# A change to a kernel

A Trainium2 kernel in raw Bass. Each change is traced through the code before it is run; then its result is given, and at the end why.

## The inputs

From the reference program:

~~~python
D_MODEL = 1024
BATCH = 1
SEQ = 1024
DEPTH = 2
GRID_W = 64
CTX_LEN = 256
N_MIXERS = 3
N_MOD = 6
EPS = 1e-6
F32 = jnp.float32
GLA_HEADS = 4
GLA_DK = D_MODEL // 2
GLA_DV = D_MODEL
GLA_HK = GLA_DK // GLA_HEADS
GLA_HV = GLA_DV // GLA_HEADS
GLA_GATE_RANK = 16
GLA_TAU = 16.0
GLA_CHUNK = 64
GLA_IN = 2 * GLA_DK + 2 * GLA_DV
MLA_HEADS = 8
MLA_NOPE = 128
MLA_ROPE = 64
MLA_QK = MLA_NOPE + MLA_ROPE
MLA_V = 128
MLA_Q_RANK = 256
MLA_KV_RANK = 128
MLA_IN = MLA_Q_RANK + MLA_KV_RANK + MLA_ROPE
MLA_QBLOCK = 128
ROPE_THETA = 10000.0
SSM_INNER = 2 * D_MODEL
SSM_HEADDIM = 64
SSM_HEADS = SSM_INNER // SSM_HEADDIM
SSM_STATE = 128
SSM_GROUPS = 4
SSM_CONV = 3
SSM_CHUNK = 64
SSM_BC = SSM_GROUPS * SSM_STATE
SSM_XBC = SSM_INNER + 2 * SSM_BC
SSM_IN = SSM_INNER + SSM_XBC + 2 * SSM_HEADS
FFN_HIDDEN = 2816
FFN_CONV = 3
N_GLA = len(range(0, DEPTH, N_MIXERS))
N_MLA = len(range(1, DEPTH, N_MIXERS))
N_SSM = len(range(2, DEPTH, N_MIXERS))
~~~

The reference program's inputs, by name, type and shape:

~~~text
x: float32 [1, 1024, 1024]
c: float32 [1, 1024]
ctx: float32 [1, 256, 1024]
c_ctx: float32 [1024]
ada_w: float32 [2, 1024, 6144]
ada_b: float32 [2, 6144]
norm_mix_w: float32 [2, 1024]
norm_ffn_w: float32 [2, 1024]
ffn_w_up: float32 [2, 1024, 5632]
ffn_conv_w: float32 [2, 3, 5632]
ffn_conv_b: float32 [2, 5632]
ffn_w_down: float32 [2, 2816, 1024]
gla_w_in: float32 [1, 1024, 3072]
gla_w_g1: float32 [1, 2, 1024, 16]
gla_w_g2: float32 [1, 2, 16, 512]
gla_b_g: float32 [1, 2, 512]
gla_norm_w: float32 [1, 256]
gla_w_out: float32 [1, 1024, 1024]
mla_w_in: float32 [1, 1024, 448]
mla_q_a_norm: float32 [1, 256]
mla_w_uq: float32 [1, 256, 1536]
mla_kv_a_norm: float32 [1, 128]
mla_w_ukv: float32 [1, 128, 2048]
mla_q_norm: float32 [1, 192]
mla_k_norm: float32 [1, 192]
mla_w_out: float32 [1, 1024, 1024]
ssm_w_in: float32 [0, 1024, 5184]
ssm_conv_w: float32 [0, 3, 3072]
ssm_conv_b: float32 [0, 3072]
ssm_dt_bias: float32 [0, 2, 32]
ssm_a_log: float32 [0, 2, 32]
ssm_d: float32 [0, 32]
ssm_norm_w: float32 [0, 2048]
ssm_w_out: float32 [0, 2048, 1024]
~~~

## The kernel

This version passes the check below. Parts that the changes do not touch are left out, as marked.

~~~python
import itertools
from contextlib import ExitStack, contextmanager
import numpy as np
import concourse.bass as bass
from concourse import mybir
F32 = mybir.dt.float32
F32R = mybir.dt.float32r
ACT = mybir.ActivationFunctionType
ALU = mybir.AluOpType
AX = mybir.AxisListType
P = 128
D = 1024
KD = D // P
CTX, SEQ = 256, 1024
# ... lines 15 to 17 left out
BANK = 512
KB = 1024
GH, GDK, GDV = 4, 128, 256
# ... lines 21 to 37 left out
BOTH_SEQ = ((0, CTX, 1), (CTX, T, 0))
# ... lines 39 to 43 left out
class Chip:
# ... lines 45 to 48 left out
        self.psf = self.ps[:, :, :].rearrange("p b n -> p (b n)")
        self.total = self.at("squares_total", 218, [P, T])
    def at(self, name, kb, shape, dt=F32):
        self.n += 1
        return self.nc.alloc_sbuf_tensor_at(f"{name}_{self.n}", shape, dt, offset=int(kb * KB))
    def sem(self, name):
        self.n += 1
        self.stage_sems.append(self.nc.alloc_semaphore(name=f"{name}_{self.n}"))
        return self.stage_sems[-1]
# ... lines 58 to 64 left out
    def sems(self, *names):
        return [self.sem(n) for n in names]
class Modulation:
    FIRST, REST0 = 16, 32
    def __init__(self, c, adaw_d):
        self.c, self.adaw_d = c, adaw_d
        c.mod = c.at("mod", 17, [P, 96, 2])
        c.normw = c.at("normw", 17.75, [P, 4, KD])
        c.ones = c.at("ones", 18, [P, P])
        c.ident = c.at("ident", 18.5, [P, P])
        c.eps = c.at("eps", 19, [P, 1])
        c.q_scale = c.at("q_scale", 20.5, [P, 2 * GH])
        self.cond = c.at("cond", 91, [P, 2, D])
        self.bias = c.at("adab", 99, [P, 96])
# ... lines 79 to 98 stand in the diff
                act.dma_start(x[:, k, :], x_d[:, k, :]).then_inc(x_in[k], 16)
                if k == 0:
# ... lines 101 to 124 stand in the diff
        w_in = [c.sem(f"adaw_ring{s}") for s in range(slots)]
        mod_set = c.sem("mod_set")
        ends = list(itertools.accumulate(len(conds(n)) for n in blocks))
        def load(sp, tile):
            if tile == 0 and opened is not None:
                sp.wait_ge(*opened)
            for i in range(tile * len(blocks) // tiles, (tile + 1) * len(blocks) // tiles):
                if i >= slots:
                    sp.wait_ge(mod_set, ends[i - slots])
                sp.dma_start(raw[:, i % slots, :], self.adaw_d[blocks[i]]).then_inc(w_in[i % slots], 16)
        @block.vector
        def _(dve):
            done = 0
            for i, n in enumerate(blocks):
                dve.wait_ge(w_in[i % slots], 16 * (i // slots + 1))
                for j in conds(n):
                    if done:
                        dve.wait_ge(mod_set, done)
                    self.dot(dve, raw[:, i % slots, :], n, j, junk).then_inc(mod_set, 1)
# ... lines 144 to 150 stand in the diff
    wide = c.at("wide", kb, [P, 3, T])
    summing = total is None
    if summing:
        total = c.at("total", kb + 20, [P, T])
    rstd = c.at("rstd", kb + 25, [P, T])
    gain = c.at("gain", 20.75, [P, KD, 2])
    gain_set, squared, added, summed, logged, rstd_set, scaled, hi_set, low_first, lo_set = c.sems(
        "gain_set", "squared", "added", "summed", "logged", "rstd_set", "scaled", "hi_set", "low_first",
        "lo_set")
    ns = len(seqs)
    base = layer * 48 + which * 24
    groups = ALL if first == 0 else LATENT
    pad = lead(groups)
    latent_rstd = c.psf[:, 6 * BANK:6 * BANK + SEQ]
# ... lines 165 to 167 left out
    def _(act):
        act.preload_act_table_set("natural_log_exp_and_others")
        for k in range(KD if summing else 0):
            if k >= 2:
                act.wait_ge(added, k - 1)
            if x_in is not None:
                act.wait_ge(x_in[k], 16)
# ... lines 175 to 177 left out
        else:
            act.wait_ge(added, KD)
            act.wait_ge(eps_set, 3)
        act.activation(total[:, span], c.psf[:, pad:pad + n], ACT.Ln, scale=1.0 / D,
                       bias=c.eps[:, :]).then_inc(logged, 1)
        act.wait_ge(logged, 1)
        if first < CTX:
            act.activation(rstd[:, first:CTX], total[:, first:CTX], ACT.Exp, scale=-0.5).then_inc(rstd_set, 1)
        act.activation(latent_rstd, total[:, CTX:T], ACT.Exp, scale=-0.5).then_inc(rstd_set, 1)
        act.wait_ge(gain_set, 1)
        for k in range(KD):
            for q, (a, b, j) in enumerate(seqs):
                act.wait_ge(scaled, ns * k + q + 1)
                act.activation(h_hi[:, k, a:b], wide[:, k % 3, a:b], ACT.Identity,
                               bias=c.mod[:, base + k, j:j + 1]).then_inc(hi_set, 1)
    @block.vector
    def _(dve):
        nj = len(seqs)
        dve.scalar_tensor_tensor(gain[:, :, 0:nj], c.mod[:, base + 8:base + 16, 0:nj], 1.0,
                                 c.normw[:, 2 * layer + which, :].unsqueeze(2).broadcast_to([P, KD, nj]),
                                 ALU.add, ALU.mult).then_inc(gain_set, 1)
        for k in range(KD if summing and x_in is None else 0):
# ... lines 200 to 202 left out
            else:
                dve.wait_ge(added, k)
                dve.tensor_tensor(total[:, span], total[:, span], wide[:, k % 2, span],
                                  ALU.add).then_inc(added, 1)
# ... lines 207 to 214 left out
        dve.wait_ge(rstd_set, 2 if first < CTX else 1)
        dve.wait_ge(gain_set, 1)
        scale(0)
        for k in range(KD):
            if k + 1 < KD:
                scale(k + 1)
            for q, (a, b, j) in enumerate(seqs):
                dve.wait_ge(hi_set, ns * k + q + 1)
                low = dve.scalar_tensor_tensor(h_lo[:, k, a:b], wide[:, k % 3, a:b], c.mod[:, base + k, j:j + 1],
                                               h_hi[:, k, a:b].bitcast(F32), ALU.add, ALU.subtract)
                low.then_inc(lo_set if q == ns - 1 else low_first, 1)
    @block.tensor
    def _(pe):
        if x_in is not None:
            pe.wait_ge(consts_in, 48)
            for k in range(KD):
                pe.wait_ge(squared, k + 1)
                for t, m in groups:
# ... lines 233 to 238 stand in the diff
        for t, m in groups:
            mm = pe.matmul(c.psf[:, pad + t - first:pad + t - first + m], c.ones[:, :], total[:, t:t + m],
                           start=True, stop=True)
        mm.then_inc(summed, 1)
    return lo_set
def weight_tiles(c, kb, kt):
    return (c.at("w_raw", kb, [P, 2, kt, P]), c.at("w_hi", kb + kt, [P, 2, kt, P], F32R),
            c.at("w_lo", kb + 2 * kt, [P, 2, kt, P], F32R))
def place_weights(c, block, w_d, kb, kt, freed):
    raw, w_hi, w_lo = weight_tiles(c, kb, kt)
    w_in, hi_set, split = c.sems("placed_in", "placed_hi_set", "placed_split")
    @block.sync
    def _(sp):
        sp.wait_ge(*freed)
        sp.dma_start(raw[:, :, :, :], w_d[0:2].rearrange("s p k n -> p s k n")).then_inc(w_in, 16)
    @block.gpsimd
    def _(pool):
        pool.wait_ge(w_in, 16)
        for s in range(2):
            pool.tensor_scalar(w_hi[:, s, :, :], raw[:, s, :, :], 1.0, 1.0, ALU.mult, ALU.mult
                               ).then_inc(hi_set, 1)
            pool.wait_ge(hi_set, s + 1)
# ... lines 261 to 266 stand in the diff
    have = 0 if placed is None else 1
    hi_set, split, done, read, squared, summed = c.sems(
        "w_hi_set", "w_split", "tile_done", "tile_read", "squared", "squares_added")
    copied = [c.sem(f"copied{s}") for s in range(2)]
    spilled = c.sem("spilled")
    span = slice(groups[0][0], T)
    w_in = [c.sem(f"w_in{s}") for s in range(2)]
    n, pad = sum(m for _, m in groups), lead(groups)
    @block.sync
# ... lines 276 to 283 stand in the diff
            return
        with sp.Fori(have, tiles // 2, 1) as i:
            for s in range(2):
                sp.wait_ge(split, i * 2 + s + 1)
                sp.dma_start(raw[:, s, :, :], w_d[i * 2 + s]).then_inc(w_in[s], 16)
        if beside is not None and on == "scalar":
            sp.dma_start(*beside).then_inc(copied[0], 16)
            sp.wait_ge(copied[0], 16)
    @block.gpsimd
    def _(pool):
        pool.sem_inc(split, 2 + 2 * have)
        with pool.Fori(have, tiles // 2, 1) as i:
            for s in range(2):
                pool.wait_ge(w_in[s], (i + (1 - have)) * 16)
                pool.wait_ge(done, i * 2 + s + 1)
                pool.nop(nofuse=True)
                pool.tensor_scalar(w_hi[:, s, :, :], raw[:, s, :, :], 1.0, 1.0, ALU.mult,
                                   ALU.mult).then_inc(hi_set, 1)
                pool.wait_ge(hi_set, i * 2 + (s + 1 - 2 * have))
                pool.tensor_tensor(w_lo[:, s, :, :], raw[:, s, :, :],
                                   w_hi[:, s, :, :].bitcast(F32), ALU.subtract).then_inc(split, 1)
    @block.tensor
    def _(pe):
        pe.sem_inc(done, 2)
        def product(s, k, at, t, m):
            for a, b in split_passes(w_hi, w_lo, x_hi, x_lo):
                mm = pe.matmul(c.psf[:, at:at + m], a[:, s, k, :], b[:, k, t:t + m],
                               start=(k == 0 and a is w_hi and b is x_hi), stop=(k == kt - 1 and a is w_lo))
            return mm
        if ready is not None:
            pe.wait_ge(split, 4)
            for k in range(kt):
                pe.wait_ge(ready, k + 1)
                for s in range(2):
                    for t, m in groups:
                        mm = product(s, k, 3 * s * BANK + pad + t - groups[0][0], t, m)
                    if k == kt - 1:
                        mm.then_inc(done, 1)
        if tokens is not None:
            turn, finished, value = tokens
            def share(g, work):
                t, m = groups[g]
                for s, k in work:
                    mm = product(s, k, 3 * s * BANK + pad + t, t, m)
                    if g == len(groups) - 1 and k == kt - 1:
                        mm.then_inc(done, 1)
            work = [(s, k) for s in range(2) for k in range(kt)]
            for n in range(groups[0][1] // P):
                turn(pe, n)
            pe.wait_ge(split, 4)
# ... lines 334 to 343 left out
        with pe.Fori(0 if ready is None and tokens is None else 1, tiles // 2, 1) as i:
            for s in range(2):
                pe.wait_ge(split, i * 2 + s + 3)
# ... lines 347 to 351 left out
    if beside is not None and on == "vector":
        @block.scalar
        def _(act):
# ... lines 355 to 359 left out
            if squares is not None:
# ... lines 361 to 371 left out
                if spill is not None:
                    act.wait_ge(spilled, 16 * tiles)
    @engine_of(block, on)
    def _(eng):
        eng.sem_inc(read, 2)
        def tile(i, s):
# ... lines 378 to 380 left out
            evacuate(eng, i * 2 + s, c.psf[:, 3 * s * BANK + pad:3 * s * BANK + pad + n]).then_inc(read, 1)
# ... lines 382 to 385 left out
        else:
            _, sq, total = squares
            def add(m, slot):
# ... lines 389 to 406 left out
def low_rank_weights(c, block, wg1_d, kb):
    raw = c.at("wg1", kb, [P, KD, 64])
    w_hi = c.at("wg1_hi", kb + 2, [P, KD, 64], F32R)
    w_lo = c.at("wg1_lo", kb + 4, [P, KD, 64], F32R)
    w_in, hi_set, split = c.sems("wg1_in", "wg1_hi_set", "wg1_split")
    @block.scalar
    def _(act):
        act.dma_start(raw[:, :, :], wg1_d).then_inc(w_in, 16)
    @block.gpsimd
    def _(pool):
        pool.wait_ge(w_in, 16)
        pool.tensor_scalar(w_hi[:, :, :], raw[:, :, :], 1.0, 1.0, ALU.mult, ALU.mult).then_inc(hi_set, 1)
        pool.wait_ge(hi_set, 1)
        pool.tensor_tensor(w_lo[:, :, :], raw[:, :, :], w_hi[:, :, :].bitcast(F32),
                           ALU.subtract).then_inc(split, 1)
    return w_hi, w_lo, split
def gla_low_rank(c, block, weights, h_hi, h_lo, g1, psum_read):
    w_hi, w_lo, split = weights
    pad = lead(ALL)
    done, ones_set, read = c.sems("g1_done", "g1_ones", "g1_read")
    @block.gpsimd
    def _(pool):
        pool.memset(g1[:, :], 1.0).then_inc(ones_set, 1)
    @block.tensor
    def _(pe):
        pe.wait_ge(split, 1)
        pe.wait_ge(*psum_read)
        for t, m in ALL:
            for k in range(KD):
                for a, b in split_passes(w_hi, w_lo, h_hi, h_lo):
                    mm = pe.matmul(c.psf[0:64, pad + t:pad + t + m], a[:, k, :], b[:, k, t:t + m],
                                   start=(k == 0 and a is w_hi and b is h_hi),
                                   stop=(k == KD - 1 and a is w_lo))
        mm.then_inc(done, 1)
    @block.scalar
    def _(act):
        act.wait_ge(done, 1)
        act.wait_ge(ones_set, 1)
        for q in (0, 32):
            act.activation(g1[q:q + RANK, :], c.psf[q:q + RANK, pad:pad + T], ACT.Copy).then_inc(read, 1)
def first_value_weights(c, block, wvr_d, w_read, ring_read):
    W = 256
    raw = c.at("wvr_raw", 61, [P, 2, KD, W])
    w_hi = c.at("wvr_hi", 181, [P, 2, KD, W], F32R)
    w_lo = c.at("wvr_lo", 197, [P, 2, KD, W], F32R)
    w_in, hi_set, split = c.sems("wvr0_in", "wvr0_hi_set", "wvr0_split")
    @block.sync
    def _(sp):
        sp.wait_ge(*w_read)
        sp.dma_start(raw[:, 0, :, :], wvr_d[0]).then_inc(w_in, 16)
    @block.gpsimd
    def _(pool):
        pool.wait_ge(w_in, 16)
        pool.wait_ge(*ring_read)
        pool.tensor_scalar(w_hi[:, 0, :, :], raw[:, 0, :, :], 1.0, 1.0, ALU.mult, ALU.mult).then_inc(hi_set, 1)
        pool.wait_ge(hi_set, 1)
        pool.tensor_tensor(w_lo[:, 0, :, :], raw[:, 0, :, :], w_hi[:, 0, :, :].bitcast(F32),
                           ALU.subtract).then_inc(split, 1)
# ... lines 465 to 476 left out
def gla_values(c, wvr_d, vr_d, h_hi, h_lo, modulate, weights, gates, g1, w2_d, tree_d):
    nc, W, RING = c.nc, 256, 5
    tiles = 2 * D // W
    raw, w_hi, w_lo = weights
    out = c.at("vr_out", 218, [P, RING, W])
    hi_set, split, done, read, small, tree_set = c.sems("wvr_hi_set", "wvr_split", "vr_done", "vr_read", "w2_in",
                                                        "tree_set")
    w_in = [c.sem(f"wvr_in{s}") for s in range(2)]
    stored = [c.sem(f"vr_stored{q}") for q in range(RING)]
    g1_copied, gate_done, gate_read, neg_set, exp_set, log_set, lg_set, lgh_set, lg_split = c.sems(
        "g1_copied", "gate_done", "gate_read", "neg_set", "exp_set", "log_set", "lg_set", "lgh_set", "lg_split")
    tree_in = c.sem("tree_in")
# ... lines 489 to 492 left out
    with c.stage() as block:
        load_more, modulated = modulate.later(block, range(48, 96), lambda n: (0, 1) if n < 64 else (0,), 3, 77,
                                              c.psf[:, 6 * BANK:8 * BANK], tiles)
        @block.sync
        def _(sp):
            for m in range(tiles):
                if m:
                    sp.wait_ge(split, m + 1)
                    sp.dma_start(raw[:, m % 2, :, :], wvr_d[m]).then_inc(w_in[m % 2], 16)
                load_more(sp, m)
            sp.wait_ge(split, tiles + 2)
            sp.wait_ge(*modulated)
            sp.dma_start(gates.tree_raw[:, :], tree_d).then_inc(tree_in, 16)
            sp.wait_ge(done, free(tiles - 2, NT))
            sp.dma_start(gates.w2[:, :], w2_d).then_inc(small, 16)
        @block.gpsimd
        def _(pool):
            pool.sem_inc(split, 3)
            for m in range(1, tiles):
                s = m % 2
                pool.wait_ge(w_in[s], (m + 1) // 2 * 16)
                pool.wait_ge(done, m * NT + 1)
                pool.nop(nofuse=True)
                pool.tensor_scalar(w_hi[:, s, :, :], raw[:, s, :, :], 1.0, 1.0, ALU.mult,
                                   ALU.mult).then_inc(hi_set, 1)
                pool.wait_ge(hi_set, m)
                pool.tensor_tensor(w_lo[:, s, :, :], raw[:, s, :, :],
                                   w_hi[:, s, :, :].bitcast(F32), ALU.subtract).then_inc(split, 1)
            pool.wait_ge(tree_in, 16)
            pool.tensor_scalar(gates.tree[:, :, :], gates.tree_raw[:, :].rearrange("p (a b) -> p a b", a=2),
                               1.0, 1.0, ALU.mult, ALU.mult).then_inc(tree_set, 1)
        @block.tensor
        def _(pe):
            def tokens(i, s, t):
# ... lines 527 to 556 left out
        def _(act):
# ... lines 558 to 560 left out
            def tokens(i, u, function):
# ... lines 562 to 602 left out
        def _(dve):
            for d in range(2):
                dve.wait_ge(gate_read, d + 1)
                if d:
                    dve.wait_ge(lg_split, d)
                dve.scalar_tensor_tensor(gates.lg[:, :], gates.x[:, :], -1.0, gates.x[:, :], ALU.mult, ALU.min
                                         ).then_inc(neg_set, 1)
                dve.wait_ge(log_set, d + 1)
                dve.scalar_tensor_tensor(gates.lg[:, :], gates.x[:, :], 0.0, gates.lg[:, :], ALU.min,
                                         ALU.subtract).then_inc(lg_set, 1)
                dve.wait_ge(lgh_set, d + 1)
                dve.tensor_tensor(gates.lg_lo[:, d, :], gates.lg[:, :], gates.lg_hi[:, d, :].bitcast(F32),
                                  ALU.subtract).then_inc(lg_split, 1)
# ... lines 616 to 659 left out
        def _(sp):
            sp.dma_start(mask[:, :, :], mask_d).then_inc(mask_in, 16)
            for at, sem in ((slice(0, 2), v_first), (slice(2, NT), v_rest)):
                sp.dma_start(v[:, at, :], vr_d[at, :, 0:D].rearrange("t p n -> p t n")).then_inc(sem, 16)
            sp.dma_start(w2[:, :], w2_d).then_inc(w2_in, 16)
        @block.gpsimd
        def _(pool):
            def body(pool, s, chunk, nxt, prev, fresh, prev_fresh):
                for u in range(U):
                    d, h = divmod(u, GH)
                    pool.wait_ge(e_set, s * U + (u + 1))
                    pool.wait_ge(turned, s * U + (u + 1))
                    for lo, hi in zip(PARTS, PARTS[1:]):
                        pool.tensor_tensor(
                            kd[u % 2][:, lo * P:hi * P].rearrange("p (b t) -> p b t", t=P),
                            e[:, u % 2, (LEVEL + lo) * P:(LEVEL + hi) * P].rearrange("p (b t) -> p b t", t=P),
                            qk[:, GH + h, bass.ds(chunk[d] * P, P)].unsqueeze(1).broadcast_to([P, hi - lo, P]),
                            ALU.mult).then_inc(k_set, 1)
            steps(pool, body)
# ... lines 679 to 925 left out
def gla_finish(c, block, o, y_hi, y_lo, gnorm_d, vr_d):
# ... lines 927 to 930 left out
    junk = c.at("squares", 103, [P, GH, GDV])
    r = c.at("r", 151, [P, 2, D])
    y = c.at("y", 159, [P, 2, D])
    small, squared, logged, rs_set, normed, gated, turned, hi_set, lo_set = c.sems(
        "small", "squared", "logged", "rs_set", "normed", "gated", "y_turned", "y_hi_set", "y_lo_set")
    r_in = [c.sem(f"r_in{s}") for s in range(2)]
    def tiles(eng, ahead, behind):
# ... lines 938 to 947 left out
    def _(sp):
        sp.dma_start(gnorm[:, :], gnorm_d.broadcast_to([P, GDV])).then_inc(small, 16)
    @block.scalar
    def _(act):
        act.preload_act_table_set("natural_log_exp_and_others")
        act.sem_inc(squared, GH)
        def sums(i, s):
# ... lines 955 to 1014 left out
HK = KD // 2
PAIRS = FT // 2
RING = 3
# ... lines 1018 to 1029 left out
def block_ffn(c, block, layer, resid, first, seqs, wup_d, conv_d, wdn_d, blocks_d, spill_d, out_d, squares):
# ... lines 1031 to 1049 left out
    raw = c.at("up_raw", 181, [P, 2, KD, P])
    s1, s2 = c.at("w_sum1", 189, [P, HK, P]), c.at("w_sum2", 191, [P, HK, P])
    w_hi = [c.at(f"w_hi{q}", 193 + 4 * q, [P, HK, P], F32R) for q in range(RING)]
    w_lo = [c.at(f"w_lo{q}", 195 + 4 * q, [P, HK, P], F32R) for q in range(RING)]
# ... lines 1054 to 1088 left out
        at = V0 if half else G0
# ... lines 1090 to 1106 left out
    def down_steps(eng, q, body, head, after=None):
# ... lines 1108 to 1233 left out
    def _(pool):
# ... lines 1235 to 1240 left out
        def split(f, s, pos, count, source):
# ... lines 1242 to 1319 left out
    def _(pe):
        for at, m in pieces(V0, n):
# ... lines 1322 to 1379 left out
        def ready(s):
# ... lines 1381 to 1418 left out
    def _(act):
# ... lines 1420 to 1440 left out
        def centre(f, half):
            act.activation(y[:, half, :], u(half), ACT.Identity,
                           scale=cw[:, bass.ds(f * 8 + (half * 4 + 1), 1)],
                           bias=cw[:, bass.ds(f * 8 + (half * 4 + 3), 1)]).then_inc(centred, 1)
# ... lines 1445 to 1500 left out
        ready = (None, None, s3_set, None, s2_set, s1_set, s4_set)
# ... lines 1502 to 1566 left out
    def _(dve):
# ... lines 1568 to 1572 left out
        if ns > 1:
            dve.tensor_tensor(shift_ctx[:, :, :], c.mod[:, base:base + KD, 1:2], c.mod[:, base:base + KD, 0:1],
                              ALU.subtract).then_inc(gain_set, 1)
# ... lines 1576 to 1584 left out
        def low_part(pos, k, source, bias):
# ... lines 1586 to 1588 left out
            if bias is None:
                dve.tensor_tensor(x_lo[name][:, k, :], source[:, k, :], hi, ALU.subtract).then_inc(x_split, 1)
# ... lines 1591 to 1599 left out
        def first_gate(f):
            dve.wait_ge(moved, f * 3 + 1)
            dve.wait_ge(product_done, f * 7 + (2 + RING))
            dve.tensor_tensor(slot(G0), slot(G0), ua[:, :], ALU.add).then_inc(mixed, 1)
        def second_gate(f):
            dve.wait_ge(moved, f * 3 + 3)
            dve.tensor_tensor(slot(G0 + W), slot(G0 + W), ua[:, :], ALU.add).then_inc(mixed, 1)
        def second_value(f, part):
# ... lines 1608 to 1613 left out
            dve.tensor_tensor(ub[:, at:at + m], here, ub[:, at:at + m], ALU.add).then_inc(mixed, 1)
            dve.wait_ge(mixed, f * sums_n + (3 + 2 * part))
            dve.tensor_tensor(here, here, ua[:, at:at + m], ALU.add).then_inc(mixed, 1)
        def first_value(f):
            dve.wait_ge(product_done, f * 7 + (7 + RING))
            dve.wait_ge(mixed, f * sums_n + (sums_n - 1))
            dve.tensor_tensor(slot(V0), slot(V0), ub[:, :], ALU.add).then_inc(mixed, 1)
# ... lines 1621 to 1652 left out
        def taps(f, half):
            dve.wait_ge(centred, f * 2 + (half + 1))
            for a, b, _ in seqs:
                a, b = a - first, b - first
                dve.scalar_tensor_tensor(
                    y[:, half, a + 1:b], u(half)[:, a:b - 1], cw[:, bass.ds(f * 8 + half * 4, 1)],
                    y[:, half, a + 1:b], ALU.mult, ALU.add).then_inc(tap, 1)
            dve.wait_ge(tap, f * tap_n + ns * (half + 1))
            behind = cw[:, bass.ds(f * 8 + (half * 4 + 2), 1)]
            if half == 0:
                for a, b, _ in seqs:
                    a, b = a - first, b - first
                    dve.scalar_tensor_tensor(y[:, 0, a:b - 1], u(0)[:, a + 1:b], behind, y[:, 0, a:b - 1],
                                             ALU.mult, ALU.add).then_inc(gate_read, 1)
            else:
                dve.scalar_tensor_tensor(late[:, 0:n - 1], late[:, 1:n], behind, y[:, 1, 0:n - 1],
                                         ALU.mult, ALU.add).then_inc(tap, 1)
# ... lines 1670 to 1677 left out
        def join(f, parity, pair):
            dve.wait_ge(kept, f + 1)
            if parity == 0:
                dve.wait_ge(block_out[3], pair * 16 + 16)
                dve.tensor_tensor(t1[:, :], late[:, W:n], even[:, 0:W], ALU.subtract).then_inc(joined, 1)
            else:
                dve.wait_ge(block_out[2], pair * 16 + 16)
                dve.wait_ge(joined, pair * 4 + 5)
                dve.tensor_tensor(t2[:, :], late[:, W:n], t1[:, :], ALU.subtract).then_inc(joined, 1)
                dve.wait_ge(block_out[5], pair * 16 + 16)
                dve.tensor_tensor(t3[:, :], late[:, W:n], even[:, W:n], ALU.subtract).then_inc(joined, 1)
                dve.wait_ge(block_out[6], pair * 16 + 16)
                dve.wait_ge(joined, pair * 4 + 6)
                dve.tensor_tensor(t4[:, :], late[:, 0:W], t2[:, :], ALU.subtract).then_inc(joined, 1)
# ... lines 1692 to 1713 left out
        def add(q, m):
# ... lines 1715 to 1743 left out
        def total_up(q):
            col = int(TO[q][-1][1]) - 1
            for m in range(HK):
# ... lines 1747 to 1752 left out
                dve.tensor_tensor(c.total[:, at:at + W], c.total[:, at:at + W], sq[:, m, :], ALU.add
                                  ).then_inc(totalled, 1)
        for q in range(1, 7):
            down_steps(dve, q, low_step, 2, {0: adds, 1: total_up} if squares and q > 3 else {0: adds})
        adds(6)
        if squares:
            total_up(6)
def load_store(c, pairs):
    done = c.sem("copied")
    with c.stage() as block:
        @block.sync
        def _(sp):
            for dst, src in pairs:
                sp.dma_start(dst, src).then_inc(done, 16)
            sp.wait_ge(done, 16 * len(pairs))
def gla_layer(c, a, x0):
    h_hi = c.at("h0_hi", 101, [P, KD, T], F32R)
    h_lo = c.at("h0_lo", 141, [P, KD, T], F32R)
    qk = c.at("qk", 21, [P, 2 * GH, T])
    g1 = c.at("g1", 213, [64, T])
    def keep(act, m, ps):
        return act.activation(qk[:, bass.ds(m, 1), :], ps.unsqueeze(1), ACT.Copy,
# ... lines 1775 to 1787 stand in the diff
    gla_values(c, a["wvr"], a["vr"], h_hi, h_lo, modulate, weights, gates, g1, a["w2"], a["tree"])
    v = c.at("v", 71, [P, NT, D])
    o = c.at("o", 111, [P, NT, D])
    gla_scan(c, qk, v, o, g1, gates, a["mask"], a["w2"], a["vr"])
    y_hi = c.at("y_hi", 21, [P, KD, T], F32R)
    y_lo = c.at("y_lo", 61, [P, KD, T], F32R)
    resid = c.at("resid", 141, [P, KD, T])
    with c.stage() as block:
        tokens = gla_finish(c, block, o, y_hi, y_lo, a["gnorm"], a["vr"])
        add_projection(c, block, a["wgo"], y_hi, y_lo, resid, ALL, BOTH_SEQ, 0, 181, (resid[:, :, :], a["xT"]),
                       c.total, tokens=tokens, spill=a["spill0"])
    return resid
def add_projection(c, block, w_d, y_hi, y_lo, resid, groups, seqs, layer, kb, load, total, ready=None,
                   tokens=None, placed=None, spill=None):
    first = groups[0][0]
    added = c.sem("resid_added")
    sq = c.at("resid_sq", kb + 3 * KD, [P, 2, T])
    def evacuate(dve, m, ps):
        for a, b, j in seqs:
            r = resid[:, bass.ds(m, 1), a:b]
            last = dve.scalar_tensor_tensor(
                r, ps[:, a - first:b - first].unsqueeze(1),
# ... lines 1810 to 1813 left out
    project(c, block, w_d, KD, KD, y_hi, y_lo, groups, kb, evacuate, on="vector", beside=load,
            squares=(resid, sq, total), ready=ready, tokens=tokens, placed=placed, spill=spill)
def block_layer(c, a, layer, resid, first, seqs, out_d=None):
# ... lines 1817 to 1820 left out
def mla_constants(c, block, a):
# ... lines 1822 to 1824 left out
    consts_in = c.sem("consts_in")
    @block.sync
    def _(sp):
        pairs = ((qa[:, :], a["qa"]), (kva[:, :], a["kva"]), (norms[:, 0:2], a["qn"]), (norms[:, 2:4], a["kn"]),
                 (half[:, :], a["eye"][2]), (fold[:, :], a["eye"][3]), (rope[:, :], a["rope"]))
        for dst, src in pairs:
            sp.dma_start(dst, src).then_inc(consts_in, 16)
        sp.wait_ge(consts_in, 16 * len(pairs))
    return qa, kva, norms, half, fold, rope
def mla_latents(c, block, raw, cq_hi, cq_lo, ckv, ckv_hi, ckv_lo, k_pe, pe_sq, consts):
# ... lines 1835 to 1841 left out
    squared, summed, logged, rstd_set, full_set, hi_set, lo_set, rotated, folded, copied = c.sems(
# ... lines 1843 to 1847 left out
    def _(act):
        for j in range(4):
            act.activation(sq[:, j, :], raw[:, j, :], ACT.Square).then_inc(squared, 1)
        for n, (at, width) in enumerate(((A, Q_RANK), (B, P))):
            act.wait_ge(summed, n + 1)
            act.activation(total[:, n, :], c.psf[:, at:at + T], ACT.Ln, scale=1.0 / width,
                           bias=c.eps[:, :]).then_inc(logged, 1)
        for n in range(2):
            act.wait_ge(logged, n + 1)
            act.activation(rstd[:, n, :], total[:, n, :], ACT.Exp, scale=-0.5).then_inc(rstd_set, 1)
        act.wait_ge(summed, 3)
        act.activation(pe_sq[:, :], c.psf[:, A:A + T], ACT.Copy).then_inc(copied, 1)
        act.wait_ge(folded, 1)
        act.activation(k_pe[:, :], c.psf[:, B:B + T], ACT.Copy).then_inc(copied, 1)
    @block.tensor
    def _(pe):
        def total_of(at, w, tiles):
            for t, m in KEYS:
                for j in tiles:
                    mm = pe.matmul(c.psf[:, at + t:at + t + m], w[:, :], sq[:, j, t:t + m],
                                   start=(j == tiles[0]), stop=(j == tiles[-1]))
            mm.then_inc(summed, 1)
        pe.wait_ge(squared, 4)
        total_of(A, c.ones, (0, 1))
        total_of(B, c.ones, (2,))
        pe.wait_ge(logged, 1)
        total_of(A, half, (3,))
        pe.wait_ge(logged, 2)
        pe.wait_ge(rotated, 1)
        for t, m in KEYS:
            mm = pe.matmul(c.psf[:, B + t:B + t + m], fold[:, :], turn[:, t:t + m], start=True, stop=True)
        mm.then_inc(folded, 1)
    @block.vector
    def _(dve):
        dve.scalar_tensor_tensor(turn[:, :], raw[:, 3, :], norms[:, 3:4], rope[:, :], ALU.mult, ALU.mult
                                 ).then_inc(rotated, 1)
        dve.wait_ge(rstd_set, 1)
        for j in range(2):
            dve.scalar_tensor_tensor(full[:, j, lat], raw[:, j, lat], qa[:, j:j + 1], rstd[:, 0, lat],
                                     ALU.mult, ALU.mult).then_inc(full_set, 1)
        dve.wait_ge(rstd_set, 2)
        dve.scalar_tensor_tensor(ckv[:, :], raw[:, 2, :], kva[:, :], rstd[:, 1, :], ALU.mult, ALU.mult
                                 ).then_inc(full_set, 1)
        for j in range(2):
            dve.wait_ge(hi_set, j + 1)
            dve.tensor_tensor(cq_lo[:, j, :], full[:, j, lat], cq_hi[:, j, :].bitcast(F32),
                              ALU.subtract).then_inc(lo_set, 1)
        dve.wait_ge(hi_set, 3)
        dve.tensor_tensor(ckv_lo[:, :], ckv[:, :], ckv_hi[:, :].bitcast(F32), ALU.subtract
                          ).then_inc(lo_set, 1)
    def rounding(pool):
        for j in range(3):
            pool.wait_ge(full_set, j + 1)
            dst, src = (cq_hi[:, j, :], full[:, j, lat]) if j < 2 else (ckv_hi[:, :], ckv[:, :])
            pool.tensor_scalar(dst, src, 1.0, 1.0, ALU.mult, ALU.mult).then_inc(hi_set, 1)
# ... lines 1903 to 1912 left out
def attention(c, block, a, cq_hi, cq_lo, ckv, ckv_hi, ckv_lo, k_pe, pe_sq, rope, norms, o2, latents):
# ... lines 1914 to 1943 left out
    (wv_in, wk_in, wq_in, w_hi_set, w_split, consts_set, piece_done, act_read, dve_read, k_sq_set, k_logged,
     k_rstd_set, k_normed, kp_set, k_hi_set, k_lo_set, q_sq_set, q_added, q_hi_set, q_pe_hi_set, fold_in, k_lo_zero,
     q_rstd_set, v_hi_set) = c.sems(
# ... lines 1947 to 1949 left out
    (s_done, max_set, neg_set, p_set, inv_set, normed, turned, pth_set, ptl_set, pv_done, o_set) = c.sems(
# ... lines 1951 to 1968 left out
    def column(t, key):
# ... lines 1970 to 1977 left out
    def _(sp):
        def load(h, slot):
            sp.dma_start(wk[:, :], a["wukv"][h, :, 0:P]).then_inc(wk_in, 16)
            sp.dma_start(wq[:, :, :], a["wuq"][h]).then_inc(wq_in, 16)
            if begins(h):
                sp.wait_ge(*rope_read)
            else:
                sp.wait_ge(piece_done, (h - 1) * NP + number("v", 0) + 1)
            sp.dma_start(wv[:, slot, :], a["wukv"][h, :, P:2 * P]).then_inc(wv_in, 16)
        def body(h, slot, follows):
            if follows:
                sp.wait_ge(w_split, h * 2 + 2)
                load(h + 1, 1 - slot)
        load(0, 0)
        sp.wait_ge(*latents_set)
        sp.dma_start(fold[:, :], a["eye"][3]).then_inc(fold_in, 16)
        heads(sp, body)
    @block.gpsimd
    def _(pool):
        def prepare(h, step, part, slot):
# ... lines 1998 to 2037 left out
            elif step == "q_pe":
                pool.wait_ge(q_sq_set, h * 4 + SQUARES["q_pe", part])
                squares = q_sq[part]
# ... lines 2041 to 2267 left out
    def _(dve):
# ... lines 2269 to 2277 left out
        def prepare(h, step, part, slot):
# ... lines 2279 to 2306 left out
            elif step == "q_fold":
                dve.wait_ge(q_pe_hi_set, h * 2 + (part + 1))
                dve.tensor_tensor(q_hi[ROPE:P, 1, half], work[ROPE:P, :], q_hi[ROPE:P, 1, half].bitcast(F32),
                                  ALU.subtract).then_inc(dve_read, 1)
# ... lines 2311 to 2363 left out
def mla_layer(c, a, resid):
    h_hi = c.at("h1_hi", 21, [P, KD, T], F32R)
    h_lo = c.at("h1_lo", 61, [P, KD, T], F32R)
    raw = c.at("latents", 101, [P, 4, T])
    def keep(act, m, ps):
        return act.activation(raw[:, bass.ds(m, 1), :], ps.unsqueeze(1), ACT.Copy)
    with c.stage() as block:
        ready = normalise(c, block, 1, 0, resid, h_hi, h_lo, 101, 0, BOTH_SEQ, c.total)
# ... lines 2372 to 2382 left out
    with c.stage() as block:
# ... lines 2384 to 2386 left out
        placed = place_weights(c, block, a["wmo"], 181, KD, pieces)
    y_hi = c.at("y1_hi", 53, [P, KD, T], F32R)
    y_lo = c.at("y1_lo", 93, [P, KD, T], F32R)
    with c.stage() as block:
        ready = split_outputs(c, block, o2, y_hi, y_lo)
        add_projection(c, block, a["wmo"], y_hi, y_lo, resid, LATENT, LATENT_SEQ, 1, 181,
                       (resid[:, :, CTX:T], a["spill"]), c.total, ready, placed=placed, spill=a["spill1"])
def split_outputs(c, block, o2, y_hi, y_lo):
    hi_set, lo_set = c.sems("y_hi_set", "y_lo_set")
    @block.scalar
    def _(act):
        for k in range(MH):
            act.activation(y_hi[:, k, CTX:T], o2[:, k, :], ACT.Copy).then_inc(hi_set, 1)
    @block.vector
    def _(dve):
        for k in range(MH):
            dve.wait_ge(hi_set, k + 1)
            dve.tensor_tensor(y_lo[:, k, CTX:T], o2[:, k, :], y_hi[:, k, CTX:T].bitcast(F32), ALU.subtract
                              ).then_inc(lo_set, 1)
    return lo_set
def build(nc, a, out):
    with ExitStack() as ctx:
        c = Chip(nc, ctx)
        x0 = c.at("x0", 21, [P, KD, T])
# ... lines 2411 to 2434 left out
def rope_table():
    n = ROPE // 4
    inv = np.float32(10000.0) ** (-np.arange(n, dtype=np.float32) / np.float32(n))
    at = np.arange(SEQ)
    ang = np.concatenate([(at // 64)[:, None].astype(np.float32) * inv,
                          (at % 64)[:, None].astype(np.float32) * inv], axis=1)
    cos, sin = np.cos(ang).T, np.sin(ang).T
    table = np.zeros((P, T), np.float32)
    table[:ROPE, :CTX] = 1.0
    table[:ROPE, CTX:] = np.concatenate([cos, cos])
    table[ROPE:, CTX:] = np.concatenate([-sin, sin])
    return table
def tiles_of(w, width):
    k, m = w.shape
    return np.ascontiguousarray(w.reshape(k // P, P, m // width, width).transpose(2, 1, 0, 3))
def columns(v):
    return np.ascontiguousarray(v.reshape(-1, P).T)
def swapped(a):
    h = a.shape[-1] // 2
    return np.concatenate([a, a[..., h:], a[..., :h]], axis=-1)
def lay_out(i):
    i = {k: np.asarray(v) for k, v in i.items()}
    tokens = np.concatenate([i["ctx"][0], i["x"][0]])
    a = {}
# ... lines 2459 to 2464 stand in the diff
    half = np.zeros((P, P), np.float32)
    half[:ROPE] = 1.0
    fold = np.tile(np.eye(ROPE, dtype=np.float32), (2, 2))
    a["eye"] = np.stack([np.ones((P, P), np.float32), np.eye(P, dtype=np.float32), half, fold])
    w = i["gla_w_in"][0]
    dk = GH * GDK
    a["wqk"] = tiles_of(w[:, :2 * dk], P)
    a["wvr"] = tiles_of(w[:, 2 * dk:], 256)
    g1 = np.zeros((D, 64), np.float32)
    w2 = np.zeros((64, dk), np.float32)
    for d in range(2):
        g1[:, 32 * d:32 * d + RANK] = i["gla_w_g1"][0, d]
        w2[32 * d:32 * d + RANK] = i["gla_w_g2"][0, d]
        w2[32 * d + RANK] = i["gla_b_g"][0, d]
    a["wg1"] = tiles_of(g1, 64)[0]
    a["w2"] = w2
    a["tree"], a["mask"] = tree_constants()
    a["gnorm"] = i["gla_norm_w"].reshape(1, GDV)
    a["wgo"] = tiles_of(i["gla_w_out"][0], P)
    for n in range(2):
        up = i["ffn_w_up"][n].reshape(D, 2, FT, P).transpose(0, 2, 1, 3).reshape(D, -1)
# ... lines 2486 to 2505 left out
def kernel(**inputs):
# ... lines 2507 to 2510 left out
    drams = {k: nc.dram_tensor(f"in_{k}", v.shape, F32, kind="ExternalInput").ap()
             for k, v in arrays.items()}
    drams["vr"] = nc.dram_tensor("vr", (NT, P, 2 * D), F32).ap()
    drams["spill"] = nc.dram_tensor("spill", (P, KD, SEQ), F32).ap()
    drams["spill0"] = nc.dram_tensor("spill0", (P, KD, T), F32).ap()
    drams["blocks0"] = nc.dram_tensor("blocks0", (7, PAIRS, P, T // 2), F32).ap()
    drams["spill1"] = nc.dram_tensor("spill1", (P, KD, SEQ), F32).ap()
    drams["blocks1"] = nc.dram_tensor("blocks1", (7, PAIRS, P, SEQ // 2), F32).ap()
# ... lines 2519 to 2523 left out
~~~

## The check

Each version is built for the chip and then run in the instruction-level simulator with its race detector on. The run must end, and the outputs must be finite and agree with the reference within bounds. A version can fail by a data race, a semaphore race, a deadlock, NaN or inf, wrong values, a read of memory that it has not written, or a refusal by the build. The simulator fills memory that was never written with NaN and refuses most reads of bytes that still belong to an earlier tile.

## Change 1, to the kernel above

~~~diff
--- before.py
+++ after.py
@@ -79,20 +79,26 @@
     def dot(self, dve, w, n, j, junk):
         return dve.tensor_tensor_reduce(junk, w, self.cond[:, j, :], 1.0, self.bias[:, n:n + 1],
                                         ALU.mult, ALU.add, self.c.mod[:, n, j:j + 1])
-    def first(self, block, x, x_d, cond_d, adab_d, normw_d, ones_d):
+    def first(self, block, x, x_d, cond_d, adab_d, normw_d, ones_d, first_d, column_d, wqk_d, w_raw):
         c = self.c
-        raw = c.at("adaw_first", 101, [P, self.FIRST, D])
-        junk = c.at("adaw_product", 211, [P, 2, D])
-        bias_in, cond_in, consts_in, cond_set, mod_set, eps_set = c.sems(
-            "adab_in", "cond_in", "consts_in", "cond_set", "mod_set", "eps_set")
+        raw = c.at("adaw_first", 101, [P, self.FIRST, KD, P])
+        column = c.at("cond_column", 211, [P, KD, 2])
+        bias_in, cond_in, column_in, consts_in, column_set, multiplied, mod_set, eps_set = c.sems(
+            "adab_in", "cond_in", "column_in", "consts_in", "column_set", "mod_multiplied", "mod_set", "eps_set")
         x_in = [c.sem(f"x_in{k}") for k in range(KD)]
         w_in = [c.sem(f"adaw_in{n}") for n in range(self.FIRST)]
+        qk_in = [c.sem(f"wqk_in{s}") for s in range(2)]
+        sums = c.psf[:, 4 * BANK:4 * BANK + 2 * self.FIRST].rearrange("p (n j) -> p n j", j=2)
         @block.sync
         def _(sp):
+            sp.dma_start(column[:, :, :], column_d).then_inc(column_in, 16)
             sp.dma_start(self.cond[:, :, :], cond_d.broadcast_to([P, 2, D])).then_inc(cond_in, 16)
             sp.dma_start(self.bias[:, :], adab_d).then_inc(bias_in, 16)
             for n in range(self.FIRST):
-                sp.dma_start(raw[:, n, :], self.adaw_d[n]).then_inc(w_in[n], 16)
+                sp.dma_start(raw[:, n, :, :], first_d[n]).then_inc(w_in[n], 16)
+                if n in (9, 11):
+                    s = (n - 9) // 2
+                    sp.dma_start(w_raw[:, s, :, :], wqk_d[s]).then_inc(qk_in[s], 16)
         @block.scalar
         def _(act):
             for k in range(KD):
@@ -101,24 +107,32 @@
                     for dst, src in ((c.ones[:, :], ones_d[0]), (c.normw[:, :, :], normw_d),
                                      (c.ident[:, :], ones_d[1])):
                         act.dma_start(dst, src).then_inc(consts_in, 16)
+            act.wait_ge(column_in, 16)
+            act.activation(column[:, :, :], column[:, :, :], ACT.Silu).then_inc(column_set, 1)
             act.wait_ge(cond_in, 16)
-            act.activation(self.cond[:, :, :], self.cond[:, :, :], ACT.Silu).then_inc(cond_set, 1)
+            act.activation(self.cond[:, :, :], self.cond[:, :, :], ACT.Silu)
         @block.vector
         def _(dve):
             dve.memset(c.eps[:, :], EPS).then_inc(eps_set, 1)
             dve.memset(c.q_scale[:, 0:GH], GDK ** -0.5).then_inc(eps_set, 1)
             dve.memset(c.q_scale[:, GH:2 * GH], 1.0).then_inc(eps_set, 1)
             dve.wait_ge(bias_in, 16)
-            dve.wait_ge(cond_set, 1)
-            for n in range(self.FIRST):
-                dve.wait_ge(w_in[n], 16)
-                for j in range(2):
-                    if n:
-                        dve.wait_ge(mod_set, 2 * n + j - 1)
-                    self.dot(dve, raw[:, n, :], n, j, junk[:, j, :]).then_inc(mod_set, 1)
-            dve.wait_ge(mod_set, 2 * self.FIRST)
+            dve.wait_ge(multiplied, self.FIRST)
+            dve.tensor_tensor(c.mod[:, 0:self.FIRST, :], sums,
+                              self.bias[:, 0:self.FIRST].unsqueeze(2).broadcast_to([P, self.FIRST, 2]), ALU.add
+                              ).then_inc(mod_set, 1)
+            dve.wait_ge(mod_set, 1)
             dve.wait_ge(consts_in, 48)
-        return x_in, consts_in, eps_set
+        def multiply(pe, k):
+            if k == 0:
+                pe.wait_ge(column_set, 1)
+            for n in range(2 * k, 2 * k + 2):
+                pe.wait_ge(w_in[n], 16)
+                for q in range(KD):
+                    mm = pe.matmul(sums[:, n, :], raw[:, n, q, :], column[:, q, :], start=(q == 0),
+                                   stop=(q == KD - 1))
+                mm.then_inc(multiplied, 1)
+        return x_in, consts_in, eps_set, multiply, qk_in
     def later(self, block, blocks, conds, slots, kb, junk, tiles, opened=None):
         c = self.c
         raw = c.at("adaw_ring", kb, [P, slots, D])
@@ -144,7 +158,7 @@
                     done += 1
         return load, (mod_set, ends[-1])
 def normalise(c, block, layer, which, x, h_hi, h_lo, kb, first, seqs, total=None, x_in=None, consts_in=None,
-              eps_set=None):
+              eps_set=None, between=None):
     nc = c.nc
     n = T - first
     span = slice(first, T)
@@ -233,6 +247,7 @@
                     mm = pe.matmul(c.psf[:, pad + t - first:pad + t - first + m], c.ones[:, :],
                                    wide[:, k % 2, t:t + m], start=(k == 0), stop=(k == KD - 1))
                 mm.then_inc(added, 1)
+                between(pe, k)
             return
         if summing:
             pe.wait_ge(added, KD)
@@ -261,6 +276,19 @@
             pool.tensor_tensor(w_lo[:, s, :, :], raw[:, s, :, :], w_hi[:, s, :, :].bitcast(F32),
                                ALU.subtract).then_inc(split, 1)
     return raw, w_hi, w_lo
+def split_placed(c, block, tiles, w_in):
+    raw, w_hi, w_lo = tiles
+    hi_set, split = c.sems("placed_hi_set", "placed_split")
+    @block.gpsimd
+    def _(pool):
+        for s in range(2):
+            pool.wait_ge(w_in[s], 16)
+            pool.tensor_scalar(w_hi[:, s, :, :], raw[:, s, :, :], 1.0, 1.0, ALU.mult, ALU.mult
+                               ).then_inc(hi_set, 1)
+            pool.wait_ge(hi_set, s + 1)
+            pool.tensor_tensor(w_lo[:, s, :, :], raw[:, s, :, :], w_hi[:, s, :, :].bitcast(F32),
+                               ALU.subtract).then_inc(split, 1)
+    return split
 def project(c, block, w_d, tiles, kt, x_hi, x_lo, groups, kb, evacuate, on="scalar", beside=None,
             squares=None, ready=None, tokens=None, load_more=None, placed=None, spill=None):
     raw, w_hi, w_lo = placed or weight_tiles(c, kb, kt)
@@ -276,8 +304,9 @@
     def _(sp):
         if load_more is not None:
             for m in range(tiles):
-                sp.wait_ge(split, m + 1)
-                sp.dma_start(raw[:, m % 2, :, :], w_d[m]).then_inc(w_in[m % 2], 16)
+                if m >= 2 * have:
+                    sp.wait_ge(split, m + 1)
+                    sp.dma_start(raw[:, m % 2, :, :], w_d[m]).then_inc(w_in[m % 2], 16)
                 if m:
                     load_more(sp, m - 1)
             load_more(sp, tiles - 1)
@@ -1775,13 +1804,17 @@
                               scale=c.q_scale[:, bass.ds(m, 1)])
     modulate = Modulation(c, a["adaw"])
     with c.stage() as block:
-        x_in, consts_in, eps_set = modulate.first(block, x0, a["xT"], a["cond"], a["adab"], a["normw"], a["eye"])
+        placed = weight_tiles(c, 61, KD)
+        x_in, consts_in, eps_set, multiply, qk_in = modulate.first(
+            block, x0, a["xT"], a["cond"], a["adab"], a["normw"], a["eye"], a["adaw_first"], a["column"], a["wqk"],
+            placed[0])
         low_rank = low_rank_weights(c, block, a["wg1"], 85)
-        ready = normalise(c, block, 0, 0, x0, h_hi, h_lo, 181, 0, BOTH_SEQ, None, x_in, consts_in, eps_set)
+        placed_split = split_placed(c, block, placed, qk_in)
+        ready = normalise(c, block, 0, 0, x0, h_hi, h_lo, 181, 0, BOTH_SEQ, None, x_in, consts_in, eps_set, multiply)
         load_more, modulated = modulate.later(block, range(16, 48), lambda n: (0, 1), 4, 181,
                                               c.psf[:, 6 * BANK:8 * BANK], 2 * GH, (ready, KD))
         psum_read, split = project(c, block, a["wqk"], 2 * GH, KD, h_hi, h_lo, ALL, 61, keep, ready=ready,
-                                   load_more=load_more)
+                                   load_more=load_more, placed=placed)
         gla_low_rank(c, block, low_rank, h_hi, h_lo, g1, psum_read)
         weights = first_value_weights(c, block, a["wvr"], split, modulated)
     gates = ScanGates(c)
@@ -2459,6 +2492,9 @@
     a["xT"] = np.ascontiguousarray(tokens.reshape(T, KD, P).transpose(2, 1, 0))
     a["cond"] = np.ascontiguousarray(np.stack([i["c"][0], i["c_ctx"]])[None])
     a["adaw"] = np.ascontiguousarray(np.concatenate([i["ada_w"][n].T for n in range(2)]).reshape(96, P, D))
+    a["adaw_first"] = tiles_of(i["ada_w"][0][:, :Modulation.FIRST * P], P)
+    a["column"] = np.ascontiguousarray(
+        np.stack([i["c"][0], i["c_ctx"]]).reshape(2, KD, P).transpose(2, 1, 0))
     a["adab"] = columns(i["ada_b"].reshape(-1))
     norms = np.stack([i["norm_mix_w"][0], i["norm_ffn_w"][0], i["norm_mix_w"][1], i["norm_ffn_w"][1]])
     a["normw"] = np.ascontiguousarray(norms.reshape(4, KD, P).transpose(2, 0, 1))
~~~

### Trace

1. The hunks in order.
 - `first`: block products move from DVE dots to PE matmuls. `adaw_first` becomes [P,16,KD,P] at 101 KiB, `cond_column` [P,KD,2] sits at 211, and sums go to PSUM bank 4, 32 columns. New semaphores are `column_in`, `column_set`, `multiplied` and `qk_in[2]`; `cond_set` is gone. SP also loads `wqk_d[0]` and `wqk_d[1]` into `w_raw`.
 - `normalise`: calls `between(pe, k)` in the `x_in` branch.
 - `split_placed`: new Pool work that returns `split`.
 - `project`: SP skips tiles below `2 * have`.
 - `gla_layer`: weight tiles at 61 made early and passed as `placed=placed`.
 - `lay_out`: two new arrays, `adaw_first` and `column`.

2. Are layout and arithmetic equal to the old dots? `tiles_of` on [1024, 2048] gives [16, 128, 8, 128], with element [n, p, q, m] = w[q*128+p, n*128+m]. `column` is [p, q, j] = c_j[q*128+p]. The product `raw[:, n, q, :]`.T @ `column[:, q, :]`, summed over q, gives mod[m, n, j]. The old rows were `ada_w.T`, the same numbers. The bias is broadcast over j, and it enters once.

3. Are the PSUM groups safe? For n=0, q=0 has start and q=7 has stop; n=1 then starts in the same bank. The Trainium skill's page on PSUM says that such a start clears written-bits over the bank but not data. Group 0 is finished by then and only read later, so its values stay. Groups for n=2..15 follow the same way, with the ones-sums starting at `pad` in a lower region between them. The DVE add has one PSUM input and one SBUF input, which is legal. It waits for `multiplied` 16, and PE has 8 calls of 2 increments. PE writes bank 4 again only in `product` at s=1 after `ready` 1, which DVE raises after that add. Ordered.

4. Do the SBUF places clash? `x0` is 21..61, weights 61..85, `wg1` 85..91, `cond` 91..99, `adab` from 99, `adaw_first` 101..165. `wide` is 181..196, total 201..206, rstd 206..211, and the column is 64 bytes at 211. `h_hi` overwrites 101..141, but only after `scaled`, which DVE raises after waiting for `multiplied` 16. No clash.

5. Who now orders the `cond` Silu, which has lost its increment? Its readers are the dots of `later` on DVE. DVE has by then waited for `rstd_set`, raised by a later ACT activation, and the ACT queue is strict FIFO. The kernel already relies on the last increment of an engine covering its earlier instructions, for example `lo_set` covering `low_first`. Closed by `dve.wait_ge(rstd_set, 2 ...)`.

6. Can PE block for ever? At k=0 it waits for `column_set`, which needs only `column_in`; at k=7 it waits for w_in[14] and w_in[15], loaded by SP without waits. ACT's later squares need `added` k-1, raised before `between` at that k. No cycle appears.

7. Counts in `project` with have=1. `pool.sem_inc(split, 2 + 2 * have)` gives 4. SP at m=1 runs `load_more(sp, 0)`, waiting for `ready` 8. At m=2 it needs split 3 and at m=3 split 4; both already hold. Pool at i=1 waits `w_in[s]` 16 and hi_set 1 and 2, and brings split to 5, 6; PE at i=1 waits for 5 and 6. At m=4 SP needs 5, at m=7 it needs 8. At the last trip i=3 split ends at 10, as before (2+8). The counts agree.

8. What tells PE that the first two tiles are split? Previously split 4 was 2 plus two completed `tensor_tensor(...).then_inc(split, 1)`. Now the `project` semaphore reaches 4 by `pool.sem_inc` alone. The real completions raise a different semaphore, `placed_split`, held in `placed_split = split_placed(...)`. No printed line waits on it; `placed=placed` passes only the tiles.

9. Does queue order on Pool stand in for that wait? The Pool stream is: `tensor_scalar` s=0, wait hi_set 1, `tensor_tensor` s=0, wait qk_in[1], `tensor_scalar` s=1, wait hi_set 2, `tensor_tensor` s=1 with an increment of `placed_split`, then `sem_inc(split, 4)`. Nothing waits between the last two. The Trainium skill's PSUM page says that semaphore operations belong to the sequencer, which waits only for earlier instructions to be dispatched, so such an increment is no completion signal. Hence split 4 can be seen while `w_lo[:, 1]` is still being written.

10. Is there another edge from that Pool instruction to PE? `ready` comes from DVE, whose chain runs through ACT, PE and DMA; none of its printed links waits for Pool. Pool's next increments, hi_set 1 at i=1, come after PE's `done` 3, too late. So PE at k=0, s=1 reads `w_lo[:, 1, 0, :]` with no order against its write. In `place_weights`, the older use, the split ran in an earlier stage than `project`; here both share one `with c.stage()`.

11. The same gap reaches SP. At m=3 it writes `raw[:, 1]` after split 4, while `tensor_tensor` s=1 still reads `raw[:, 1]`. The wait for `ready` 8 makes this late in practice, but does not order it. Values would therefore most likely be right in a plain run; the fault is an unordered pair for a race detector.

12. Weighing. Arithmetic, space, PSUM and counts hold. The fault met first is PE's read of `w_lo[:, 1]` against Pool's last write in `split_placed`, with `placed_split` never awaited; the DMA into `raw[:, 1]` comes second. The remaining doubt is whether the detector credits a `sem_inc` with the completion of Pool work ahead of it. The forecast is a data race.

Verdict before the run: it fails with a data race (chance of passing: 27 in 100).

### Result

The version failed with a data race.

~~~text
RaceCondition: Single-core race (core 0)
READ(w_lo_17_66) without proper synchronization with prior op WRITE(w_lo_17_66) which is Pool instruction #11, but this READ is only synchronized with Pool instructions through #10.
Prior Instruction I-140 :  PL TensorTensor wait:S[placed_hi_set_60]>=2 out=[dt.float32r@w_lo_17_66_set+1024:[[2048, 128], [1, 1024]]] in=[dt.float32@w_raw_15_64_set+1024:[[2048, 128], [1, 1024]], dt.float32@w_hi_16_65_set+1024:[[2048, 128], [1, 1024]]] op=AluOpType.subtract  update:S[placed_split_61]++1
Current Instruction I-737 :  PE Matmult out=[dt.float32@ps_set+1792:[[4096, 128], [1, 256]]] in=[dt.float32r@h0_hi_3_51_set:[[10240, 128], [1, 256]], dt.float32r@w_lo_17_66_set+1024:[[2048, 128], [1, 128]]] start_tensor_calc=False stop_tensor_calc=False tile_size=(128, 128) tile_position=(0, 0) 
~~~

## Trying a fix

Steps 8 to 10 found this fault. Pool instruction #11 is the `tensor_tensor` that raises `placed_split_61`; the wait for `placed_hi_set_60` credits only #10, and PE instruction I-737 reads `w_lo_17_66` at +1024, slot 1. Step 11's DMA needs the same missing completion wait before `sem_inc`.

~~~diff
--- before.py
+++ after.py
@@ -289,4 +289,5 @@
             pool.tensor_tensor(w_lo[:, s, :, :], raw[:, s, :, :], w_hi[:, s, :, :].bitcast(F32),
                                ALU.subtract).then_inc(split, 1)
+        pool.wait_ge(split, 2)
     return split
 def project(c, block, w_d, tiles, kt, x_hi, x_lo, groups, kb, evacuate, on="scalar", beside=None,
~~~

Pool now sees both low-part writes complete before `pool.sem_inc(split, 2 + 2 * have)`, so PE's wait for 4 and SP's waits for 3 and 4 cover #11. Both increments of `placed_split` are already issued ahead of the wait, so no deadlock arises, and no count or space changes. The remaining risk is a second fault in later trips of `project` or in left-out lines, such as the returned counts; steps 3 to 7 make that small. Chance of passing: 88 in 100.

The patched version passed the check.

The run confirms that `pool.wait_ge(split, 2)` suffices for the check; the patched version was not run on a chip. The patch cures the fault: `sem_inc` now follows both subtracts, for PE and for SP. It gives up only Pool issuing later work past an unfinished subtract. SP's pair was not tested alone.

## Why change 1 failed

The Trainium skill's PSUM page gives the deciding rule: a semaphore operation of the sequencer waits for dispatch of earlier engine instructions, not for their completion. A chip is therefore exposed to stale `w_lo`, though PE reaches the read late; no run here showed a wrong value. In the passing kernel, `project` got 2 of its 4 from `sem_inc` and 2 from real subtracts of its own; `place_weights` ran in an earlier `c.stage()`.

The trace in hindsight. Steps 8 and 9 decided it, and step 10 excluded another edge; they hold. The doubt in step 12, whether the detector credits a bare `sem_inc` with earlier Pool work, is settled: it did not cover the last subtract.

Step 3 rested on the left-out `lead`; the message bears it out, since 1792 - 3 * 512 gives a pad of 256, so the ones-sums span columns 256 to 1536, below bank 4.

The second pair, step 11's reload of `raw[:, 1]`, was not reported; the patched version orders it through the same Pool wait. It keeps the unsignalled `cond` Silu of step 5, and passes.

To carry over. When work is moved out of a loop and its count is replaced by a bare `sem_inc`, check that the increment itself, or else every consumer, is ordered after the completion of the moved instructions, for example by a wait on the semaphore that they really increment. This holds both for their outputs and for reuse of their inputs.
